# A change to a kernel

A Trainium2 kernel in Tile. Each change is traced through the code before it is run; then its result is given, and at the end why.

## The inputs

From the reference program:

~~~python
D_MODEL = 1024
BATCH = 1
SEQ = 256
DEPTH = 1
GRID_W = 64
CTX_LEN = 256
N_MOD = 6
EPS = 1e-6
MLA_HEADS = 4
MLA_Q_RANK = 256
MLA_KV_RANK = 128
MLA_NOPE = 128
MLA_ROPE = 64
MLA_V = 128
MLA_QK = MLA_NOPE + MLA_ROPE
ROPE_AXIS = MLA_ROPE // 2
ROPE_BASE = 10000.0
Q_BLOCK = 128
ML_HEADS = 4
ML_QK = 64
ML_V = 128
ML_CHUNK = 64
CONV_W = 3
FGATE_BIAS_LO = 3.0
FGATE_BIAS_HI = 6.0
MLA_COLS = MLA_Q_RANK + MLA_KV_RANK + MLA_ROPE
ML_COLS = 2 * ML_HEADS * ML_QK + 2 * ML_HEADS * ML_V + 4 * ML_HEADS
IN_COLS = MLA_COLS + ML_COLS
MIX_WIDTH = MLA_HEADS * MLA_V + ML_HEADS * ML_V
PEER_HEADS = 8
N_KEYS = 128
N_EXPERTS = N_KEYS * N_KEYS
PEER_DK = 256
PEER_DKH = PEER_DK // 2
PEER_TOPK = 16
PEER_BLOCK = 128
DEPTH_2 = 2
HEAD_DIM = 64
N_ATTN_HEADS = 8
ATTN_WIDTH = N_ATTN_HEADS * HEAD_DIM
DILATED_PATTERNS = ((128, 1), (512, 4), (2048, 16))
ROPE_THETA = 10000.0
NEG_INF = -1e30
N_DELTA_HEADS = 4
DELTA_DK = 128
DELTA_DV = 128
DELTA_K_WIDTH = N_DELTA_HEADS * DELTA_DK
def setup_inputs(seed=0):
    out = dict(first_inputs(seed))
    for name, value in second_inputs(seed + 1).items():
        if name != "x":
            out[name + "_2"] = value
    return out
def setup_inputs(seed=0):
    import zlib
    import numpy as np
    out = dict(_drawn_inputs(seed))
    spreads = {}
    factors = {'g_norm1': 8.0,
     'g_cq': 8.0,
     'g_ckv': 8.0,
     'g_qn': 8.0,
     'g_kn': 8.0,
     'b_igate': 64.0,
     'g_mlstm': 51.064,
     'g_norm2': 22.992,
     'ffn_conv_b_2': 26.751,
     'dn_norm_w_2': 8.0,
     'norm_pre_mix_2': 4.618,
     'norm_post_mix_2': 7.254,
     'norm_pre_ffn_2': 5.313,
     'norm_post_ffn_2': 7.549}
    for name, (base, spread) in spreads.items():
        noise = np.random.default_rng([zlib.crc32(name.encode()), seed]).standard_normal(out[name].shape)
        drawn = base * np.exp(spread * noise) if base else spread * noise
        out[name] = __import__('jax').numpy.asarray(drawn.astype(out[name].dtype))
    for name, factor in factors.items():
        out[name] = (out[name] * factor).astype(out[name].dtype)
    return out
~~~

## The kernel

This version passes the check below. Parts that the changes do not touch are left out, as marked.

~~~python
from contextlib import ExitStack
import ml_dtypes
import numpy as np
import concourse.bass as bass
import concourse.tile as tile
from concourse import mybir
F32 = mybir.dt.float32
F32R = mybir.dt.float32r
BF = mybir.dt.bfloat16
F16 = mybir.dt.float16
U32 = mybir.dt.uint32
AF = mybir.ActivationFunctionType
OP = mybir.AluOpType
AX = mybir.AxisListType
PSUM = bass.MemoryType.PSUM
P = 128
D = 1024
T = 256
KD = D // P
EPS = 1e-6
NEG = -1e30
MLA_H, NOPE, ROPE, QK = 4, 128, 64, 192
ML_H = 4
CH = 32
NB = T // CH
PH, NKEY, TOPK = 8, 128, 16
NJ1 = 36
LAG = 3
WS = 16384.0
PLO = 1000
GR = 82
PD = 1
GD = 0
VP = 3
NE = 1
POOLQ = 3, 7, 11, 15
POOLU = 2, 4, 6, 9, 11, 13, 16, 18, 20, 23, 25, 27, 30, 32, 34
LOS = 4
XY = 2
WARM = 15
WARM2 = 12
DLAG = 4
TAILF = 5
TAILV = 5
NRAW = 6
NWIDE = 40
AVF = 4, 6, 8, 10
TLF = 11, 12, 13, 14, 15, 16
AHEAD = 16
AH, HD = 8, 64
DH = 4
FF = 2816
NFF = FF // P
# ... lines 54 to 99 left out
    rows, cols = tt // 64, tt % 64
# ... lines 101 to 137 left out
def _fm2(w, cols):
    return np.concatenate([_fm(w, cols[:P]).reshape(P, -1), _fm(w, cols[P:]).reshape(P, -1)], 1)
def _fm(w, cols):
    w = np.asarray(w)[:, cols]
    return np.ascontiguousarray(w.reshape(-1, P, w.shape[1]).transpose(1, 0, 2))
def _col(v):
    return np.asarray(v).reshape(-1, P).T
# ... lines 145 to 151 left out
    wa = g["w_ada"][0]
# ... lines 153 to 171 left out
    eu = g["expert_u"][0].reshape(P, 64, 2, KD, P)
# ... lines 173 to 176 left out
    def add(name, m):
        VEC[name] = (sum(x.shape[1] for x in cols), m.shape[1])
        cols.append(m)
# ... lines 180 to 205 left out
        def add2(name, m):
            VEC2[name] = (sum(x.shape[1] for x in cols), m.shape[1])
            cols.append(m)
# ... lines 209 to 219 left out
class Split:
    def __init__(self, hi, lo):
        self.hi, self.lo = hi, lo
    def __getitem__(self, i):
        return Split(self.hi[i], self.lo[i])
    def r(self, pat, **k):
        return Split(self.hi.rearrange(pat, **k), self.lo.rearrange(pat, **k))
class Kern:
    def __init__(self, nc, tc, I, out, dbg=None):
        self.nc, self.tc, self.I, self.out = nc, tc, I, out
        self.dbg = dbg or {}
        self.mods = {}
        self.spool = None
        self.wide = None
    def bank(self, shape=(P, 512)):
        return self.ps.tile([P, 512], F32, tag="b", name="b")
    def mm3(self, out, L, R, start, stop):
        mm = self.nc.tensor.matmul
        mm(out, L.hi, R.hi, start=start, stop=False, skip_group_check=True)
        mm(out, L.hi, R.lo, start=False, stop=False, skip_group_check=True)
        self.lastmm = mm(out, L.lo, R.hi, start=False, stop=stop, skip_group_check=True)
    def mm(self, out, l, r, start=True, stop=True):
        self.nc.tensor.matmul(out, l, r, start=start, stop=stop, skip_group_check=True)
    def split(self, src, shape, hi="act", lo="dve"):
        d = self.SS(shape)
        self.split_into(d, src, hi, lo)
        return d
    def split_into(self, dst, src, hi="act", lo="dve"):
        nc = self.nc
        if hi == "act":
            nc.scalar.activation(dst.hi, src, AF.Copy)
        else:
            nc.vector.tensor_copy(dst.hi, src)
        e = nc.vector if lo == "dve" else nc.gpsimd
        e.tensor_tensor(dst.lo, src, dst.hi.bitcast(F32), op=OP.subtract)
    def v(self, name, i=0, n=1):
        o, m = VEC[name]
        return self.vec[:, o + i:o + i + n]
    def raw(self, src, i=0, k=1, n=1024):
        raw = self.wpool.tile([P, 1040], F32, tag="raw", name="raw", bufs=NRAW)[:, :n]
        self.nc.sync.dma_start(raw, src[:, i * n:(i + 1) * n])
        return raw if k == 1 else raw.rearrange("p (k c) -> p k c", k=k)
    def wtile(self, n):
        pool, bufs = self.spool or (self.wpool, 2)
        h = pool.tile([P, 1024], F32R, tag="wh", name="wh", bufs=bufs)
        l = pool.tile([P, 1024], F32R, tag="wl", name="wl", bufs=bufs)
        return Split(h, l)[:, :n]
    def wsplit(self, src, n=1024, **kw):
        s = self.wtile(n)
        if len(src.shape) == 3:
            s = s.r("p (k c) -> p k c", k=src.shape[1])
        self.split_into(s, src, **kw)
        return s
    def wtail(self, src):
        out = []
        for hf in range(2):
            out.append(self.SS([P, 512], "wt"))
            self.split_into(out[hf], src[:, hf * 512:(hf + 1) * 512])
        return out
    def finish(self, acc, parts):
        for b in range(2):
            for hf in range(2):
                for n, (a, w) in enumerate(parts):
                    self.mm3(acc[2 * b + hf], a[:, b * P:(b + 1) * P], w[hf], False, n == len(parts) - 1)
    def upmm(self, w, hT, out):
        for k in range(KD):
            self.mm3(out, w[:, k], hT[k], k == 0, k == KD - 1)
        return out
    def stack(self, pieces):
        n = len(pieces) * P
        out = [self.SS([P, 2, n], "st") for _ in range(KD // 2)]
        for i, src in enumerate(pieces):
            for k2, d in enumerate(out):
                self.split_into(d[:, :, i * P:(i + 1) * P], src[:, 2 * k2:2 * k2 + 2])
        return out
    def stacked(self, ws, hT, b, toks):
        pts, n = [self.bank() for _ in ws], 2 * P
        self.rowmm([(pt[:, :n], [w[k // 2][:, k % 2] for k in range(KD)]) for w, pt in zip(ws, pts)], hT, b)
        yield
        for pt in pts:
            toks.append(self.S([P, n], name="tok"))
            self.nc.scalar.activation(toks[-1], pt[:, :n], AF.Copy)
        yield
    def rowmm(self, sums, hT, b):
        o = slice(b * P, (b + 1) * P)
        for out, w in sums:
            for k in range(KD):
                self.mm(out, hT[k].hi[:, o], w[k].hi, k == 0, False)
                self.mm(out, hT[k].hi[:, o], w[k].lo, False, False)
        for out, w in sums:
            for k in range(KD):
                self.mm(out, hT[k].lo[:, o], w[k].hi, False, k == KD - 1)
    def unstack(self, toks, out):
        for b, t in enumerate(toks):
            for i in range(2):
                self.nc.tensor.transpose(out[:, i * T + b * P:i * T + (b + 1) * P], t[:, i * P:(i + 1) * P], self.ident)
    def warm(self, n):
        pw = self.bank()
        for _ in range(n):
            self.mm(pw[:, :P], self.ident, self.ident)
    def row_sums(self, out, i, n, t):
        self.mm(out[:n, :t.shape[1]], self.pick[:, 7 - i:7 - i + n], t, start=(i == 0), stop=(i == n - 1))
    def row_cols(self, out, rows):
        n, m = rows.shape
        r = self.S([n, m], name="rc")
        self.nc.scalar.activation(r, rows, AF.Copy)
        self.cols_of(out, r)
    def cols_of(self, out, r):
        n, m = r.shape
        for b in range(m // P):
            self.mm(out[:, b * n:(b + 1) * n], r[:, b * P:(b + 1) * P], self.ident[:n, :n])
    def rsqrt(self, a):
# ... lines 332 to 341 left out
        self.last = v.scalar_tensor_tensor(r, u, 5.266789859856189, q, op0=OP.add, op1=OP.mult)
        return r
    def rsqrt_cols(self, src, n, scale):
        a = self.S([P, n], name="rqa")
        self.nc.vector.tensor_scalar(a, src, scale, EPS, op0=OP.mult, op1=OP.add)
        return self.rsqrt(a)
    def bcast_row(self, out, col, start=True):
        self.mm(out, col.to_broadcast([P, P]), self.ident, start=start)
    def dump(self, name, ap):
        if name in self.dbg:
            if isinstance(ap, list):
                for i in range(4):
                    self.nc.sync.dma_start(self.dbg[name][:, i // 2, i % 2 * 512:(i % 2 + 1) * 512], ap[i])
            else:
                self.nc.sync.dma_start(self.dbg[name], ap)
    def S(self, shape, dt=F32, name="t"):
        n = (2 if dt in (BF, F16) else 4) * int(np.prod(shape[1:]))
        if self.wide is not None and 1024 < n <= 2080:
            return self.wide.tile(list(shape), dt, tag="w", name=name, bufs=NWIDE)
        c = min(c for c in self.classes if n <= c)
        return self.pool.tile(list(shape), dt, tag=f"c{c}", name=name, bufs=self.classes[c])
    def pair(self):
        t = self.R((P, 2, T), F32R)
        return Split(t[:, 0], t[:, 1])
    def SS(self, shape, name="s"):
        return Split(self.S(shape, F32R, name + "h"), self.S(shape, F32R, name + "l"))
    def build(self):
        nc, tc, I = self.nc, self.tc, self.I
        with ExitStack() as es:
            cp = self.cp = es.enter_context(tc.tile_pool(name="cp", bufs=1))
            self.vec = cp.tile(list(I["vec"].shape), F32, name="vec")
            self.ident = cp.tile([P, P], F32, name="ident")
            self.eps = cp.tile([P, 1], F32, name="eps")
            self.ones = cp.tile([P, P], F32, name="ones")
            nc.vector.memset(self.eps, EPS)
            nc.vector.memset(self.ones, 1.0)
            self.half = cp.tile([P, 2], F32, name="half")
            nc.vector.memset(self.half, 0.0)
            self.pick = cp.tile([P, 15], F32, name="pick")
# ... lines 381 to 386 left out
            self.rp = es.enter_context(tc.tile_pool(name="rp", bufs=1, side="right", reuse_waits="tile"))
            self.xpool = ExitStack()
            self.x = self.xpool.enter_context(tc.tile_pool(name="xx", bufs=1, side="right")).tile([P, 2, D], F32, name="x")
            self.X = [self.x[:, b, h * 512:(h + 1) * 512] for b in range(2) for h in range(2)]
            self.ps = es.enter_context(tc.tile_pool(name="ps", bufs=8, space=PSUM, reuse_waits="tile"))
            self.wpool = es.enter_context(tc.tile_pool(name="wp", bufs=2, reuse_waits="tile"))
            acc = self.peer(*self.block1())
            self.block2(acc)
    def R(self, shape=(P, 512), dt=F32):
        return self.rp.tile(list(shape), dt, tag="r", name="r", bufs=8)
    def block1(self):
        nc, tc, I = self.nc, self.tc, self.I
        H = ExitStack()
        hpool = H.enter_context(tc.tile_pool(name="hp", bufs=1, side="right"))
        early = ExitStack()
        epool = early.enter_context(tc.tile_pool(name="ep", bufs=1))
# ... lines 403 to 405 left out
        cx = epool.tile([P, 2, D], F32, name="cx")
        src = [cx[:, 0], cx[:, 1], self.x[:, 0], self.x[:, 1]]
# ... lines 408 to 411 left out
        s2 = self.S([P, KD, 2], name="s2")
        nc.scalar.activation(s2, cc, AF.Silu)
        self.s2 = self.cp.tile([P, KD, 32], F32, name="s2p")
# ... lines 415 to 417 left out
        for i in range(4):
            junk = epool.tile([P, D], BF, tag="junk", name="junk", bufs=2)
# ... lines 420 to 424 left out
        mod = self.mods[0] = self.cp.tile([P, 16, 2], F32, name="mod0")
        a1 = self.S([P, KD, 2], name="a1")
        LAT = slice(T, 512)
        pkv, pkr, pcq = [self.bank() for _ in range(3)]
        bg = self.cp.tile([P, 16], F32, name="bg")
        hT, ws = [], []
# ... lines 431 to 446 left out
                nc.vector.tensor_tensor(half[:, m], pv[:, 0, m], self.v("b_ada", 8 * m + c).to_broadcast([P, 2]),
                                        op=OP.add)
                nc.vector.tensor_tensor(mod[:, 8 * m + c], pv[:, 1, m], half[:, m], op=OP.add)
            nc.vector.tensor_scalar(a1[:, c], mod[:, 8 + c], 1.0, self.v("g1", c), op0=OP.add, op1=OP.mult)
        def feature(c):
# ... lines 452 to 454 left out
            h = Split(self.R(dt=F32R), hpool.tile([P, 512], F32R, name=f"hTl{c}"))
            h32 = epool.tile([P, 512], F32, tag="h32", name="h32", bufs=3)
# ... lines 457 to 465 left out
        def latents(c):
            for w, o in ws[:2]:
                self.mm3(o, w[:, c], hT[c], c == 0, c == KD - 1)
        def weight(i, f, o):
            w = self.SS([P, 1024], "w1").r("p (k c) -> p k c", k=KD)
            self.split_into(w, self.raw(I["w1"][i], f, KD))
            ws.append((w, o))
# ... lines 473 to 490 left out
        self.pool = b1.enter_context(tc.tile_pool(name="b1", bufs=1, reuse_waits="tile"))
        self.classes = {128: 36, 512: 6, 1024: 18, 2048: 16, 4096: 8, 8192: 4}
        def proj(i, f, sl, out, w=None):
            if w is None:
                w = self.wsplit(self.raw(I["w1"][i], f, KD))
            for k in range(KD):
                self.mm3(out, w[:, k], hT[k][:, sl], k == 0, k == KD - 1)
        mix = self.SS([P, 8, T], "mix")
        ml = {}
        def lane_in():
# ... lines 501 to 531 left out
            def values():
                vS = ml["v"] = self.S([P, 4, 512], name="vS")
                pvs = [self.bank() for _ in range(4)]
                for hf in range(2):
                    for k2 in range(2):
                        w = self.wsplit(self.raw(I["w1"][4 + hf], k2, 2))
                        for i in range(4):
                            for k in range(2):
                                kk = hf * 4 + k2 * 2 + k
                                self.mm3(pvs[i], hT[kk][:, i * P:(i + 1) * P], w[:, k], kk == 0, kk == KD - 1)
                        yield
# ... lines 543 to 545 left out
            def forget():
                ml["dec"] = yield from self.decays(gate)
            yield from self.glanes(forget(), values())
            og = ml["og"] = self.S([P, ML_H, T], name="og")
            for hf in range(2):
                po = self.bank()
                for f in range(2):
                    proj(6 + hf, f, LAT, po[:, f * T:(f + 1) * T])
                    yield
                nc.scalar.activation(og[:, 2 * hf:2 * hf + 2], po.rearrange("p (f t) -> p f t", f=2), AF.Sigmoid)
            for h in range(ML_H):
                nc.vector.tensor_scalar(og[:, h], og[:, h], self.v("gml", h), None, op0=OP.mult)
            yield
        def lane():
            yield from lane_in()
            H.close()
            late = ExitStack()
            self.lp = late.enter_context(tc.tile_pool(name="lp", bufs=1, side="right", reuse_waits="tile"))
            yield from self.mlstm(ml, mix, half)
            late.close()
        def ada():
            for part in (1, 2):
                for _ in self.ada_steps(part):
                    yield
                    yield
        ys = []
        def project(k2):
            for k in range(2):
                w = self.wsplit(self.raw(I["w_out"][k2], k))
                kk = 2 * k2 + k
                for i in range(4):
                    b, hf = divmod(i, 2)
                    self.mm3(ys[i], mix[:, kk, b * P:(b + 1) * P], w[:, hf * 512:(hf + 1) * 512], kk == 0, kk == 7)
                yield
        def half():
            ys.extend(self.bank() for _ in range(4))
            yield from project(0)
            yield from project(1)
        self.lanes(self.mla(pkv, pkr, pcq, mix), lane(), ada())
        self.dump("mixh", mix.hi.bitcast(F32))
        self.dump("mixl", mix.lo.bitcast(F32))
        gb = self.row(self.mods[1], 0, [self.R() for _ in range(2)])
        parts = []
        for k2 in (2, 3):
            for k in range(2):
                w = self.SS([P, D], "wt")
                self.split_into(w, self.raw(I["w_out"][k2], k))
                parts.append((mix[:, 2 * k2 + k], [w[:, :512], w[:, 512:]]))
        self.finish(ys, parts)
        b1.close()
        return ys, gb
    def row(self, mod, m0, gb):
        for hf in range(2):
            pb = self.bank()
            for i in range(4):
                self.bcast_row(pb[:, i * P:(i + 1) * P], mod[:, m0 + hf * 4 + i, 0:1])
            self.nc.scalar.activation(gb[hf], pb, AF.Copy)
        return gb
    def join(self, ys, row, post, out=None, scale=None, bias=None, pair=None, early=None):
        nc = self.nc
        hT = None if out is not None else [pair() for _ in range(KD)]
        def squares(src):
            ss = self.S([P, 2], name="jss")
            for hf in range(2):
                self.mark = nc.scalar.activation(self.S([P, 512], BF, name="jj"), src[hf], AF.Square,
                                                 scale=1.0 / 32.0, accum_out=ss[:, hf:hf + 1])
            return ss
        def rs_of(ss):
            a = self.S([P, 1], name="jtt")
            nc.vector.tensor_scalar(a, ss[:, 0:1], ss[:, 1:2], EPS, op0=OP.add, op1=OP.add)
            return self.rsqrt(a)
        def update(b):
            y, xs, ts = ys[2 * b:2 * b + 2], self.X[2 * b:2 * b + 2], []
            if post:
                ss = squares(y)
            for hf in range(2):
                ts.append(self.S([P, 512], name="jt"))
                nc.vector.tensor_tensor(ts[hf], y[hf], row[hf], op=OP.mult)
            if post:
                rs = rs_of(ss)
            yield
            for hf in range(2):
                if post:
                    self.last = nc.vector.scalar_tensor_tensor(xs[hf], ts[hf], rs, xs[hf], op0=OP.mult, op1=OP.add)
                else:
                    self.last = nc.vector.tensor_tensor(xs[hf], ts[hf], xs[hf], op=OP.add)
                if out is not None:
                    nc.sync.dma_start(out[b * P:(b + 1) * P, hf * 512:(hf + 1) * 512], xs[hf])
            yield
        def norm(b):
            rs = rs_of(squares(self.X[2 * b:2 * b + 2]))
            yield
            dgs.append(self.S([P, P], name="jdg"))
            self.mark = nc.scalar.activation(dgs[b], self.ident, AF.Copy, scale=rs)
            yield
        def features(b):
            xs, o, low = self.X[2 * b:2 * b + 2], slice(b * P, (b + 1) * P), []
            for c in range(KD):
                pt = self.bank()[:, :P]
                self.mm(pt, xs[c // 4][:, c % 4 * P:(c % 4 + 1) * P], dgs[b])
                self.mark = nc.scalar.activation(hT[c].hi[:, o], pt, AF.Copy if bias is None else AF.Identity,
                                                 bias=0.0 if bias is None else bias[:, c:c + 1],
                                                 scale=scale[:, c:c + 1])
                low.append(pt)
            yield
            for c, pt in enumerate(low):
                if c == LOS:
                    yield
                hi, lo = hT[c].hi[:, o], hT[c].lo[:, o]
                if bias is None:
                    nc.vector.scalar_tensor_tensor(lo, pt, scale[:, c:c + 1], hi.bitcast(F32),
                                                   op0=OP.mult, op1=OP.subtract)
                else:
                    h32 = self.S([P, P], name="h32")
                    nc.vector.tensor_scalar(h32, pt, scale[:, c:c + 1], bias[:, c:c + 1], op0=OP.mult, op1=OP.add)
                    nc.vector.tensor_tensor(lo, h32, hi.bitcast(F32), op=OP.subtract)
            yield
        after = self.tc.issue_after
        dgs = []
        u0, u1, n0, n1, f0, f1 = update(0), update(1), norm(0), norm(1), features(0), features(1)
        next(u0)
        next(u0)
        if out is not None:
            with after(self.last.ins):
                next(u1)
                next(u1)
            return None
        next(n0)
        with after(self.last.ins), after(self.mark.ins):
            next(u1)
        with after(self.mark.ins):
            next(n0)
        next(u1)
        with after(self.last.ins):
            next(f0)
            if early is not None:
                next(f0)
                e = early(hT)
            else:
                self.warm(WARM)
            with after(self.mark.ins):
                next(n1)
        if early is None:
            for _ in f0:
                pass
        else:
            with after(self.last.ins):
                for _ in f0:
                    pass
            next(e)
            with after(self.last.ins), after(self.mark.ins):
                next(e)
        next(n1)
        for _ in f1:
            pass
        return hT
    def peer(self, ys, gb):
        nc, tc, I = self.nc, self.tc, self.I
        st = ExitStack()
        pool = st.enter_context(tc.tile_pool(name="pe", bufs=1, reuse_waits="tile"))
        a2 = pool.tile([P, KD], F32, name="a2")
        nc.vector.scalar_tensor_tensor(a2, self.mods[2][:, 0:8, 0], 1.0, self.v("g2", 0, 8), op0=OP.add, op1=OP.mult)
        pre = self.wsplit(self.raw(I["w_pq"][0], 0, KD))
        nt = ExitStack()
        self.pool = nt.enter_context(tc.tile_pool(name="nt", bufs=1, side="right", reuse_waits="tile"))
        self.classes = {128: 24, 512: 4, 1024: 4, 2048: 4}
        hT = self.join(ys, gb, False, scale=a2, bias=self.mods[1][:, 8:16, 0], pair=self.pair)
        self.dump("x1", self.x)
        xs = nc.dram_tensor("x_wait", [P, 2 * D], F32).ap()
        for i in range(4):
            nc.sync.dma_start(xs[:, i * 512:(i + 1) * 512], self.X[i])
        nt.close()
        self.xpool.close()
        IJ = pool.tile([P, 2, T], F16, name="IJ")
        W2 = pool.tile([P, 2, T], F16, name="W2")
        io32 = pool.tile([P, P], F32, name="io32")
        nc.sync.dma_start(io32, I["iota"])
        iota = pool.tile([P, P, 4], F16, name="iota")
        nc.vector.tensor_copy(iota, io32[:, :, None].to_broadcast([P, P, 4]))
        g1s = st.enter_context(tc.tile_pool(name="g1", bufs=1, reuse_waits="tile"))
        H1 = g1s.tile([P, NJ1, T], F32, name="H1")
        tk = ExitStack()
        tp = tk.enter_context(tc.tile_pool(name="tk", bufs=1, reuse_waits="tile"))
        def up(j, lo):
            w = self.wsplit(self.raw(I["eu"][j // 2], j % 2), lo=lo).r("p (k c) -> p k c", k=KD)
            return self.upmm(w, hT, self.bank()[:, :T])
        def first():
            for j in range(NJ1):
                pa = up(j, "pool" if j in POOLU else "dve")
                self.last = self.lastmm
                nc.scalar.activation(H1[:, j], pa, AF.Gelu)
                yield
        skey = tp.tile([P, 16, NKEY], F32, name="skey")
        nc.sync.dma_start(skey, I["skey"])
        SV = tp.tile([P, 2, 2 * PH, TOPK], F32, name="SV")
        SI = tp.tile([P, 2, 2 * PH, TOPK], U32, name="SI")
        def second():
            ch = self.choose(tp, SV, SI, IJ, W2)
            for hp in range(16):
                w = pre
                if hp:
                    w = self.wsplit(self.raw(I["w_pq"][hp // 2], hp % 2, KD), lo="pool" if hp in POOLQ else "dve")
                pq = self.bank()
                for k in range(KD):
                    self.mm3(pq[:, :T], w[:, k], hT[k], k == 0, k == KD - 1)
                q = tp.tile([P, T], F32, tag="pq", name="pq", bufs=2)
                nc.scalar.activation(q, pq[:, :T], AF.Copy)
                yield
                sc = self.bank()
                for b in range(2):
                    self.mm(sc[:, b * P:(b + 1) * P], q[:, b * P:(b + 1) * P], skey[:, hp])
                for b in range(2):
                    o = (hp % 2, hp // 2 * 2 + b)
                    self.top16(tp, sc[:, b * P:(b + 1) * P], SV[:, o[0], o[1]], SI[:, o[0], o[1]])
                if hp % 2:
                    yield
                    next(ch)
                if hp % 4 == 3:
                    yield
                    next(ch)
                    yield
                    next(ch)
            next(ch)
            self.rest = ch
        self.spool = tp, 4
        self.lanes(second(), first())
        with self.tc.issue_after(self.last.ins):
            for _ in self.rest:
                pass
# ... lines 775 to 779 left out
        g2s = g2.enter_context(tc.tile_pool(name="g2", bufs=1, reuse_waits="tile"))
        H2 = g2s.tile([P, NKEY - NJ1, T], F32, name="H2")
        K1 = lambda shape, dt: pool.tile(shape, dt, tag="k2", name="k1", bufs=6)
        def Hj(j):
            return H1[:, j] if j < NJ1 else H2[:, j - NJ1]
        pend, cols, toks = [], NJ1, 0
        def drain():
            nonlocal toks
            pg, ts = pend.pop(0)
            pv = pg.rearrange("p (t j) -> p j t", t=4)
            nc.vector.scalar_tensor_tensor(H1[:, :, ts], pv[:, :NJ1], 1.0 / WS, H1[:, :, ts], op0=OP.mult, op1=OP.mult)
            m = cols - NJ1
            if m:
                nc.vector.scalar_tensor_tensor(H2[:, :m, ts], pv[:, NJ1:cols], 1.0 / WS, H2[:, :m, ts],
                                               op0=OP.mult, op1=OP.mult)
            if cols < NKEY:
                nc.scalar.activation(H2[:, m:, ts], pv[:, cols:], AF.Copy, scale=1.0 / WS)
            toks = ts.stop
        def prepare(t0):
            ts = slice(t0, t0 + 4)
            B = [P, P, 4]
            oo = pool.tile([P, 2, P, 4], F16, tag="k2", name="oo", bufs=6)
            ow = pool.tile([P, 2, P, 4], F16, tag="k2", name="ow", bufs=6)
            for i in (1, 0):
                nc.vector.tensor_tensor(oo[:, i], iota, IJ[:, i, None, ts].to_broadcast(B), op=OP.is_equal)
            for h in range(2):
                nc.gpsimd.tensor_tensor(ow[:, h], oo[:, 1], W2[:, h, None, ts].to_broadcast(B), op=OP.mult)
            ready.append((oo, ow, ts))
        def group():
            oo, ow, ts = ready.pop(0)
            pg = self.bank()
            for i in range(4):
                for h in range(2):
                    self.mm(pg[:, i * P:(i + 1) * P], oo[:, 0, :, i], ow[:, h, :, i], start=h == 0, stop=h == 1)
            pend.append((pg, ts))
            if len(pend) > LAG:
                drain()
        order = list(range(NJ1, NKEY)) + list(range(NJ1))
        parted = []
        def part(j):
            hb = K1([P, 2, T], F32R)
            hh = Split(hb[:, 0], hb[:, 1])
            self.split_into(hh, Hj(j))
            parted.append(hh)
        n, ready = 0, []
        for j in range(NJ1, NKEY):
            while n < 64 and n * GR < (j + 1 - NJ1 - GD) * 64:
                prepare(4 * n)
                n += 1
            pa = up(j, "dve" if j % PLO else "pool")
            if toks:
                ga = K1([P, T], F32)
                nc.scalar.activation(ga[:, :toks], pa[:, :toks], AF.Gelu)
                nc.vector.tensor_tensor(Hj(j)[:, :toks], ga[:, :toks], Hj(j)[:, :toks], op=OP.mult)
            if toks < T:
                nc.scalar.activation(Hj(j)[:, toks:], pa[:, toks:], AF.Gelu)
            cols = j + 1
            while len(ready) > (PD if n < 64 else 0):
# ... lines 838 to 843 left out
        self.X = [self.R() for _ in range(4)]
# ... lines 845 to 847 left out
        for n, j in enumerate(order):
            if j == 0:
                g2.close()
                self.wide = self.wpools.enter_context(tc.tile_pool(name="wd", bufs=1, side="right",
# ... lines 852 to 869 left out
    def top16(self, tp, src, val, idx):
        nc = self.nc
        n = src.shape[1]
        m = tp.tile([P, n], F32, tag=f"tm{n}", name="tm", bufs=2)
        nc.vector.max(val[:, 0:8], src)
        nc.vector.max_index(idx[:, 0:8], val[:, 0:8], src)
        nc.vector.match_replace(m, val[:, 0:8], src, -3.0e38)
        nc.vector.max(val[:, 8:16], m)
        nc.vector.max_index(idx[:, 8:16], val[:, 8:16], m)
    def choose(self, tp, SV, SI, IJ, W2):
        nc = self.nc
        n = 4 * TOPK
        io32 = tp.tile([P, TOPK, n], F16, name="io32")
        io16 = tp.tile([P, TOPK], F32, name="io16")
        nc.sync.dma_start(io16, self.I["iota"][:, 0:TOPK])
        nc.vector.tensor_copy(io32, io16[:, :, None].to_broadcast([P, TOPK, n]))
        best = tp.tile([P, 2 * PH, TOPK], F32, name="best")
        pos = tp.tile([P, 2 * PH, TOPK], U32, name="pos")
        ijw = tp.tile([P, 3, 2, PH, TOPK], F32, name="ijw")
# ... lines 889 to 892 left out
        T2 = lambda nm, dt=F32, m=1: tp.tile([P, m, n] if m > 1 else [P, n], dt, tag=nm, name=nm, bufs=2)
        v = nc.vector
        for h in range(PH):
            cand = tp.tile([P, 2, o], F32, tag="cand", name="cand", bufs=2)
            hb = slice(2 * h, 2 * h + 2)
            for a0, a1, w, at in stairs:
                B = [P, 2, a1 - a0, w]
# ... lines 900 to 925 left out
            sif = tp.tile([P, 2 * TOPK, 4], F16, tag="sif", name="sif", bufs=2)
            v.tensor_copy(sif.rearrange("p (q c) g -> p q g c", q=2), SI[:, :, hs])
            yield
            eq = tp.tile([P, 2, TOPK, n], F16, tag="eq", name="eq", bufs=1)
            B = [P, 2, TOPK, n]
# ... lines 931 to 941 left out
        B = [P, 2 * PH, TOPK]
        e = tp.tile(B, F32, name="ex")
        nc.vector.tensor_tensor(e, best, best[:, :, 0:1].to_broadcast(B), op=OP.subtract)
        nc.scalar.activation(e, e, AF.Exp)
        sm = tp.tile([P, 2 * PH], F32, name="sm")
        nc.vector.tensor_reduce(sm, e, axis=AX.X, op=OP.add)
        rc = tp.tile([P, 2 * PH], F32, name="rc")
# ... lines 949 to 953 left out
        for b in range(2):
# ... lines 955 to 960 left out
            hi = tp.tile([P, P], F32, tag="whi", name="whi", bufs=2)
# ... lines 962 to 965 left out
    def glanes(self, *gens):
        gens = list(gens)
        while gens:
            for g in list(gens):
                try:
                    next(g)
                except StopIteration:
                    gens.remove(g)
            yield
    def lanes(self, *gens):
        for _ in self.glanes(*gens):
            pass
    def pipe(self, units, depth=1):
        live = []
        for u in units:
            live.append(u)
            next(u)
            yield
            if len(live) > depth:
                for _ in live.pop(0):
                    yield
        for u in live:
            for _ in u:
                yield
    def ada_steps(self, part):
        nc = self.nc
        pa = self.bank()
        for k in range(KD):
            for j in range(4):
                if j % 2 == 0:
                    wa = self.raw(self.I["w_ada"][part - 1, k], j // 2)
                nc.tensor.matmul(pa[32 * j:32 * j + 32], self.s2[:, k], wa[:, j % 2 * 512:(j % 2 + 1) * 512],
                                 start=(k == 0), stop=(k == KD - 1), tile_position=(0, 32 * j),
                                 skip_group_check=True)
            yield
        rows = self.cp.tile([P, 512], F32, tag="arow", name="arow")
        nc.scalar.activation(rows, pa, AF.Copy)
        pt = self.bank()
        for q in range(4):
            nc.tensor.transpose(pt[:, q * P:(q + 1) * P], rows[:, q * P:(q + 1) * P], self.ident)
        mod = self.cp.tile([P, 16, 2], F32, name=f"mod{part}")
        pv = pt.rearrange("p (q j r) -> p j q r", q=4, j=4)
        bias = self.v("b_ada", part * 16, 16).rearrange("p (j q) -> p j q", j=4)
        mv = mod.rearrange("p (j q) c -> p j q c", j=4)
        for c in range(2):
            nc.vector.tensor_tensor(mv[:, :, :, c], pv[:, :, :, c], bias, op=OP.add)
        self.mods[part] = mod
        yield
    def decays(self, gate):
        nc, I = self.nc, self.I
        mseq = self.S([P, 14 * P], name="mseq")
        nc.sync.dma_start(mseq, I["mseq"])
        pm = self.S([P, 12 * NB], name="pm")
        nc.sync.dma_start(pm, I["pm"])
# ... lines 1020 to 1031 left out
        nc.scalar.activation(t[3], t[2], AF.Ln)
        nc.vector.scalar_tensor_tensor(t[4], t[2], -1.0, t[1], op0=OP.add, op1=OP.subtract)
        nc.vector.reciprocal(t[5], t[2])
        nc.vector.tensor_tensor(t[4], t[4], t[5], op=OP.mult)
        nc.vector.tensor_tensor(t[3], t[3], t[4], op=OP.subtract)
        lf = self.S(sh, name="lfr")
        nc.vector.scalar_tensor_tensor(lf, z, 0.0, t[3], op0=OP.min, op1=OP.subtract)
        yield
        ig = gate[:, :, 0:8]
# ... lines 1041 to 1093 left out
    def mlstm(self, ml, mix, half):
# ... lines 1095 to 1098 left out
        def unit(h, blk):
# ... lines 1100 to 1102 left out
            S = self.bank()
# ... lines 1104 to 1121 left out
            for d in range(2):
                E = Dms[d]
# ... lines 1124 to 1133 left out
            if blk == 0:
                PTs[h] = [self.lp.tile([P, 4, T], F32, tag="PT", name="PT", bufs=4) for d in range(2)]
            PT = PTs[h]
# ... lines 1137 to 1151 left out
        yield from self.pipe([unit(h, blk) for h in range(ML_H) for blk in range(2)])
# ... lines 1153 to 1167 left out
        yield from self.glanes(tail(), half())
    def transpose_scaled(self, Pm, col, dst, tq, alt=False):
        nc = self.nc
        n = Pm.shape[1] // P
# ... lines 1172 to 1175 left out
        pt = self.bank()
        for sc in range(n):
            nc.tensor.transpose(pt[:, sc * P:(sc + 1) * P], Pm[:, sc * P:(sc + 1) * P], self.ident)
        pv = pt[:, :n * P].rearrange("p (s t) -> p s t", s=n)
# ... lines 1180 to 1183 left out
    def rope(self, t, n, tab, perm):
        nc = self.nc
        pr = self.bank()
        self.mm(pr[:, :n], perm, t)
        sw = self.S([P, n], name="sw")
        nc.vector.tensor_tensor(sw, pr[:, :n], tab[:, n:], op=OP.mult)
        nc.vector.tensor_tensor(t, t, tab[:, :n], op=OP.mult)
        nc.vector.tensor_tensor(t, t, sw, op=OP.add)
    def mla(self, pkv, pkr, pcq, mix):
        nc, I = self.nc, self.I
# ... lines 1194 to 1206 left out
        nc.scalar.activation(ckv, pkv, AF.Copy, scale=self.v("gckv"))
# ... lines 1208 to 1305 left out
        def unit(h, blk):
# ... lines 1307 to 1314 left out
            S = self.bank()
# ... lines 1316 to 1328 left out
            PT = PTs[h]
# ... lines 1330 to 1337 left out
        yield from self.pipe([unit(h, blk) for h in range(MLA_H) for blk in range(2)])
    def v2(self, name, i=0, n=1):
        o, m = VEC2[name]
        return self.vec2[:, o + i:o + i + n]
    def block2(self, ys):
        nc, tc, I = self.nc, self.tc, self.I
        st = ExitStack()
        self.pool = st.enter_context(tc.tile_pool(name="b2", bufs=1, reuse_waits="tile"))
        self.classes = {128: 40, 512: 8, 1024: 34, 4096: 3}
        row, post = self.gb, False
        K = self.K = {}
        for l in range(2):
            self.vec2 = self.pool.tile(list(I[f"vec2{l}"].shape), F32, tag="vec2", name="vec2", bufs=2)
# ... lines 1351 to 1357 left out
    def post_row(self, l, i):
        t = self.S([P, D], name="post")
        self.nc.sync.dma_start(t, self.I[f"post{l}"][i:i + 1, :].to_broadcast([P, D]))
        return [t[:, :512], t[:, 512:]]
    def const(self, name):
        if name not in self.K:
            t = self.K[name] = self.pool.tile(list(self.I[name].shape), F32, name="k" + name)
            self.nc.sync.dma_start(t, self.I[name])
        return self.K[name]
    def values_piece(self, l):
        sb = self.raw(self.I[f"wv{l}"], len(self.avw) // 2, 2, 1040)
        for k in range(2):
            self.avw.append(self.split(sb[:, k], [P, 520]))
    def mixer(self, l, ys, row, post):
        nc, tc, I = self.nc, self.tc, self.I
        pre = self.wsplit(self.raw(I[f"wi{l}"][0], 0, KD))
# ... lines 1374 to 1376 left out
        def values(hT, b):
            pv, h = [self.bank() for _ in range(2)], 260
            self.rowmm([(pv[i][:, :h], [w[:, i * h:(i + 1) * h] for w in avw]) for i in range(2)], hT, b)
            yield
            nc.vector.tensor_copy(gate[:, b], pv[1][:, 512 - h:h])
            nc.scalar.activation(av[:, b, :h], pv[0][:, :h], AF.Copy)
            nc.scalar.activation(av[:, b, h:], pv[1][:, :512 - h], AF.Copy)
            yield
        hT = self.join(ys, row, post, scale=self.v2("npm", 0, 8), pair=lambda: self.SS([P, T], "h"),
                       early=lambda hT: values(hT, 0))
        self.dump(f"xi{l}", self.X)
        def proj(i, f, out, w=None):
            if w is None:
                w = self.wsplit(self.raw(I[f"wi{l}"][i], f, KD), lo="pool" if f else "dve")
            self.upmm(w, hT, out)
        for _ in values(hT, 1):
# ... lines 1393 to 1431 left out
    def project(self, l, k2, mix, out):
        for k in range(2):
            w = self.wsplit(self.raw(self.I[f"wo{l}"][k2], k))
            kk = 2 * k2 + k
            for i in range(4):
                b, hf = divmod(i, 2)
                self.mm3(out[i], mix[kk][:, b * P:(b + 1) * P], w[:, hf * 512:(hf + 1) * 512], kk == 0, kk == 7)
            yield
    def attn(self, l, av, proj, mix, out):
# ... lines 1441 to 1458 left out
        PT = {}
        def unit(pr, blk):
# ... lines 1461 to 1463 left out
            E = self.S([P, 2, T], name="aE")
            for a in range(2):
                S = self.bank()
# ... lines 1467 to 1503 left out
        yield from self.glanes(heads(1), self.pipe([unit(pr, blk) for pr in range(2) for blk in range(2)], 2))
        out.extend(self.bank() for _ in range(4))
        yield from self.glanes(self.pipe([unit(pr, blk) for pr in range(2, 4) for blk in range(2)], 2),
                               self.project(l, 0, mix, out))
        for _ in range(XY):
            yield
        yield from self.project(l, 1, mix, out)
    def delta(self, c, gate, zg, mix):
# ... lines 1512 to 1515 left out
        W = lambda n, s=[P, 4, P]: self.S(s, name=n)
# ... lines 1517 to 1610 left out
        QK = decT
# ... lines 1612 to 1644 left out
        for lev in range(1, 7):
            Z = []
# ... lines 1647 to 1688 left out
        R = W("dR")
# ... lines 1690 to 1722 left out
        for i in range(2):
# ... lines 1724 to 1731 left out
            yield
    def ffn(self, l, ys, row):
        nc, I = self.nc, self.I
        def piece(f, g):
            return self.raw(I[f"fi{l}"][f], g, KD)
        ws, toks = [self.stack([piece(f, g) for g in range(2)]) for f in range(NE)], ([], [])
        hT = self.join(ys, row, True, scale=self.v2("npf", 0, 8), pair=lambda: self.SS([P, T], "h"),
                       early=lambda hT: self.stacked(ws, hT, 0, toks[0]))
        for _ in self.stacked(ws, hT, 1, toks[1]):
            pass
        self.dump(f"xm{l}", self.X)
        def up(f):
            pu = self.bank()
            if f < NE:
                self.unstack([t[f] for t in toks], pu)
            for g in range(2 if f >= NE else 0):
                with self.tc.issue_after(self.mark.ins):
                    w = self.wsplit(piece(f, g))
                self.upmm(w, hT, pu[:, g * T:(g + 1) * T])
            u = self.S([P, 2, T], name="u")
            for g in range(2):
                i = g * NFF + f
                src = pu[:, g * T:(g + 1) * T]
                nc.scalar.activation(u[:, g], src, AF.Identity, scale=self.v2("fc", 2 * 44 + i), bias=self.v2("fb", i))
                for j in (1, 2):
                    nc.vector.scalar_tensor_tensor(u[:, g, j:], src[:, :T - j], self.v2("fc", (2 - j) * 44 + i),
                                                   u[:, g, j:], op0=OP.mult, op1=OP.add)
            nc.scalar.activation(u[:, 0], u[:, 0], AF.Gelu_apprx_tanh)
            nc.gpsimd.tensor_tensor(u[:, 0], u[:, 0], u[:, 1], op=OP.mult)
            return self.split(u[:, 0], [P, T])
        acc = []
        def down(f, a):
            w = self.wsplit(self.raw(I[f"fo{l}"][f // 2], f % 2))
            for i in range(4):
                b, hf = divmod(i, 2)
                self.mm3(acc[i], a[:, b * P:(b + 1) * P], w[:, hf * 512:(hf + 1) * 512], f == 0, False)
        pend, tail = [], []
        def ahead(n):
            while len(tail) < min(n, TAILF):
                f = NFF - TAILF + len(tail)
                tail.append(self.wtail(self.raw(I[f"fo{l}"][f // 2], f % 2)))
# ... lines 1773 to 1787 left out
_OUT = ((1, T, D), "float32")
def kernel(**inputs):
    import concourse.bacc as bacc
    from concourse.bass_utils import run_bass_kernel_spmd
    arrays = host(inputs)
    nc = bacc.Bacc("TRN2", target_bir_lowering=False, num_devices=1)
    I = {k: nc.dram_tensor("in_" + k, v.shape, mybir.dt.from_np(v.dtype), kind="ExternalInput").ap()
         for k, v in arrays.items()}
    out = nc.dram_tensor("out_0_dram", _OUT[0], mybir.dt.from_np(np.dtype(_OUT[1])), kind="ExternalOutput").ap()
    with tile.TileContext(nc) as tc:
        Kern(nc, tc, I, out).build()
    r = run_bass_kernel_spmd(nc, [{"in_" + k: v for k, v in arrays.items()}], core_ids=[0])
    return r.results[0]["out_0_dram"]
~~~

## The check

Each version is built for the chip and then run in the instruction-level simulator with its race detector on. The run must end, and the outputs must be finite and agree with the reference within bounds. A version can fail by a data race, a semaphore race, a deadlock, NaN or inf, wrong values, a read of memory that it has not written, or a refusal by the build. The simulator fills memory that was never written with NaN and refuses most reads of bytes that still belong to an earlier tile. Tile gives a tile its slot at its first write; tiles of one tag take their slots in the order in which the code first writes them, while other ready work may be reordered; a deadlock over slots is found when the kernel is built.

## Change 1, to the kernel above

~~~diff
--- before.py
+++ after.py
@@ -564,8 +564,8 @@
             yield from self.mlstm(ml, mix, half)
             late.close()
         def ada():
-            for part in (1, 2):
-                for _ in self.ada_steps(part):
+            for steps in (self.ada_steps(1), self.ada_half(0)):
+                for _ in steps:
                     yield
                     yield
         ys = []
@@ -601,7 +601,7 @@
                 self.bcast_row(pb[:, i * P:(i + 1) * P], mod[:, m0 + hf * 4 + i, 0:1])
             self.nc.scalar.activation(gb[hf], pb, AF.Copy)
         return gb
-    def join(self, ys, row, post, out=None, scale=None, bias=None, pair=None, early=None):
+    def join(self, ys, row, post, out=None, scale=None, bias=None, pair=None, early=None, fill=None):
         nc = self.nc
         hT = None if out is not None else [pair() for _ in range(KD)]
         def squares(src):
@@ -670,6 +670,8 @@
                 next(u1)
                 next(u1)
             return None
+        if fill is not None:
+            return self.join_filled(hT, scale, bias, fill, u1, n0, n1, dgs)
         next(n0)
         with after(self.last.ins), after(self.mark.ins):
             next(u1)
@@ -699,6 +701,59 @@
         for _ in f1:
             pass
         return hT
+    def join_filled(self, hT, scale, bias, fill, u1, n0, n1, dgs):
+        nc, after = self.nc, self.tc.issue_after
+        pts = []
+        def turn(b):
+            xs = self.X[2 * b:2 * b + 2]
+            for g in range(2):
+                pts.append(self.bank())
+                for i in range(4):
+                    c = 4 * g + i
+                    self.mm(pts[-1][:, i * P:(i + 1) * P], xs[g][:, i * P:(i + 1) * P], dgs[b])
+        def src(b, c):
+            return pts[2 * b + c // 4][:, c % 4 * P:(c % 4 + 1) * P]
+        def upper(b, cs):
+            for c in cs:
+                self.mark = nc.scalar.activation(hT[c].hi[:, b * P:(b + 1) * P], src(b, c), AF.Identity,
+                                                 bias=bias[:, c:c + 1], scale=scale[:, c:c + 1])
+        def lower(b, cs=range(KD)):
+            o = slice(b * P, (b + 1) * P)
+            for c in cs:
+                h32 = self.S([P, P], name="h32")
+                self.last = nc.vector.tensor_scalar(h32, src(b, c), scale[:, c:c + 1], bias[:, c:c + 1],
+                                                    op0=OP.mult, op1=OP.add)
+                nc.gpsimd.tensor_tensor(hT[c].lo[:, o], h32, hT[c].hi[:, o].bitcast(F32), op=OP.subtract)
+        next(n0)
+        with after(self.last.ins), after(self.mark.ins):
+            next(u1)
+        with after(self.mark.ins):
+            next(n0)
+        next(u1)
+        turn(0)
+        upper(0, range(3))
+        with after(self.last.ins), after(self.mark.ins):
+            next(n1)
+        for _ in range(4):
+            next(fill)
+        with after(self.mark.ins):
+            upper(0, range(3, 6))
+        with after(self.last.ins):
+            lower(0, range(6))
+        with after(self.mark.ins):
+            next(n1)
+        turn(1)
+        with after(self.mark.ins):
+            upper(0, range(6, 8))
+            last = self.last
+            with after(last.ins):
+                lower(0, range(6, 8))
+            upper(1, range(KD))
+        for _ in range(4):
+            next(fill)
+        with after(self.last.ins):
+            lower(1)
+        return hT
     def peer(self, ys, gb):
         nc, tc, I = self.nc, self.tc, self.I
         st = ExitStack()
@@ -706,10 +761,19 @@
         a2 = pool.tile([P, KD], F32, name="a2")
         nc.vector.scalar_tensor_tensor(a2, self.mods[2][:, 0:8, 0], 1.0, self.v("g2", 0, 8), op0=OP.add, op1=OP.mult)
         pre = self.wsplit(self.raw(I["w_pq"][0], 0, KD))
+        pre2 = self.wsplit(self.raw(I["eu"][0], 0)).r("p (k c) -> p k c", k=KD)
+        fill = self.ada_half(1)
         nt = ExitStack()
         self.pool = nt.enter_context(tc.tile_pool(name="nt", bufs=1, side="right", reuse_waits="tile"))
         self.classes = {128: 24, 512: 4, 1024: 4, 2048: 4}
-        hT = self.join(ys, gb, False, scale=a2, bias=self.mods[1][:, 8:16, 0], pair=self.pair)
+        hT = self.join(ys, gb, False, scale=a2, bias=self.mods[1][:, 8:16, 0], pair=self.pair,
+                       fill=fill)
+        marks = self.mark.ins, self.last.ins
+        def behind(n, make):
+            if n > 3:
+                return make()
+            with self.tc.issue_after(marks[0]), self.tc.issue_after(marks[1]):
+                return make()
         self.dump("x1", self.x)
         xs = nc.dram_tensor("x_wait", [P, 2 * D], F32).ap()
         for i in range(4):
@@ -721,13 +785,17 @@
         io32 = pool.tile([P, P], F32, name="io32")
         nc.sync.dma_start(io32, I["iota"])
         iota = pool.tile([P, P, 4], F16, name="iota")
-        nc.vector.tensor_copy(iota, io32[:, :, None].to_broadcast([P, P, 4]))
+        with self.tc.issue_after(marks[1]):
+            nc.vector.tensor_copy(iota, io32[:, :, None].to_broadcast([P, P, 4]))
         g1s = st.enter_context(tc.tile_pool(name="g1", bufs=1, reuse_waits="tile"))
         H1 = g1s.tile([P, NJ1, T], F32, name="H1")
         tk = ExitStack()
         tp = tk.enter_context(tc.tile_pool(name="tk", bufs=1, reuse_waits="tile"))
         def up(j, lo):
-            w = self.wsplit(self.raw(I["eu"][j // 2], j % 2), lo=lo).r("p (k c) -> p k c", k=KD)
+            w = pre2
+            if j:
+                w = behind(j, lambda: self.wsplit(self.raw(I["eu"][j // 2], j % 2), lo=lo))
+                w = w.r("p (k c) -> p k c", k=KD)
             return self.upmm(w, hT, self.bank()[:, :T])
         def first():
             for j in range(NJ1):
@@ -744,7 +812,8 @@
             for hp in range(16):
                 w = pre
                 if hp:
-                    w = self.wsplit(self.raw(I["w_pq"][hp // 2], hp % 2, KD), lo="pool" if hp in POOLQ else "dve")
+                    w = behind(hp, lambda: self.wsplit(self.raw(I["w_pq"][hp // 2], hp % 2, KD),
+                                                       lo="pool" if hp in POOLQ else "dve"))
                 pq = self.bank()
                 for k in range(KD):
                     self.mm3(pq[:, :T], w[:, k], hT[k], k == 0, k == KD - 1)
@@ -757,9 +826,12 @@
                 for b in range(2):
                     o = (hp % 2, hp // 2 * 2 + b)
                     self.top16(tp, sc[:, b * P:(b + 1) * P], SV[:, o[0], o[1]], SI[:, o[0], o[1]])
+                if hp == 3:
+                    next(fill)
                 if hp % 2:
                     yield
-                    next(ch)
+                    with self.tc.issue_after(marks[1]):
+                        next(ch)
                 if hp % 4 == 3:
                     yield
                     next(ch)
@@ -803,7 +875,7 @@
             for i in (1, 0):
                 nc.vector.tensor_tensor(oo[:, i], iota, IJ[:, i, None, ts].to_broadcast(B), op=OP.is_equal)
             for h in range(2):
-                nc.gpsimd.tensor_tensor(ow[:, h], oo[:, 1], W2[:, h, None, ts].to_broadcast(B), op=OP.mult)
+                nc.vector.tensor_tensor(ow[:, h], oo[:, 1], W2[:, h, None, ts].to_broadcast(B), op=OP.mult)
             ready.append((oo, ow, ts))
         def group():
             oo, ow, ts = ready.pop(0)
@@ -1011,6 +1083,30 @@
             nc.vector.tensor_tensor(mv[:, :, :, c], pv[:, :, :, c], bias, op=OP.add)
         self.mods[part] = mod
         yield
+    def ada_half(self, hf):
+        nc = self.nc
+        n = 2 * P
+        pa = self.bank()
+        for k in range(KD):
+            wa = self.raw(self.I["w_ada"][1, k], hf)
+            for j in range(4):
+                nc.tensor.matmul(pa[32 * j:32 * j + 32, :n], self.s2[:, k], wa[:, j * n:(j + 1) * n],
+                                 start=(k == 0), stop=(k == KD - 1), tile_position=(0, 32 * j),
+                                 skip_group_check=True)
+            yield
+        rows = self.cp.tile([P, 512], F32, tag="arow", name="arow")[:, :n]
+        nc.scalar.activation(rows, pa[:, :n], AF.Copy)
+        pt = self.bank()
+        for q in range(2):
+            nc.tensor.transpose(pt[:, q * P:(q + 1) * P], rows[:, q * P:(q + 1) * P], self.ident)
+        if hf == 0:
+            self.mods[2] = self.cp.tile([P, 16, 2], F32, name="mod2")
+        pv = pt[:, :n].rearrange("p (q j r) -> p j q r", q=2, j=4)
+        bias = self.v("b_ada", 32 + 8 * hf, 8).rearrange("p (j q) -> p j q", j=4)
+        mv = self.mods[2][:, 8 * hf:8 * hf + 8].rearrange("p (j q) c -> p j q c", j=4)
+        for c in range(2):
+            nc.vector.tensor_tensor(mv[:, :, :, c], pv[:, :, :, c], bias, op=OP.add)
+        yield
     def decays(self, gate):
         nc, I = self.nc, self.I
         mseq = self.S([P, 14 * P], name="mseq")
~~~

### Trace

1. The diff, hunk by hunk.
   - `ada`: part 2 becomes `ada_half(0)`.
   - `join` gains `fill` and branches to `join_filled`.
   - `join_filled` is new: banks of tag "b" in `pts`, `h32` tiles of class 512 in `nt`, `hT` pairs of tag "r", the subtract on gpsimd.
   - `peer`: `pre2` (tags "wh"/"wl"), `fill = self.ada_half(1)`, `marks`, `behind`, and an ordering block round the `iota` copy.
   - `up`: j = 0 takes `pre2`; other j go through `behind`.
   - `second`: `behind` for hp > 0, `next(fill)` at hp 3, an ordering block round `next(ch)`.
   - `prepare`: the `ow` product moves to VectorE.
   - `ada_half` is new: bank `pa`, "raw" tiles, "arow", bank `pt`, `mods[2]`.

2. Indices of `ada_half`. The old code reads 2048 columns per k as j*512 + q*128, chunk 4j+q. The new code takes `raw(self.I["w_ada"][1, k], hf)`, columns hf*1024 to hf*1024+1023, and `wa[:, j * n:(j + 1) * n]` with n = 256. Group j, block q is chunk 8hf+2j+q. For hf=1, j=3, q=1 that is chunk 15, columns 1920 to 2047. The transposed free index is q*128+32j+r, which "(q j r)" with q=2, j=4 splits with r=32. `mv` puts it at 8hf+2j+q, and the bias is `v("b_ada", 32 + 8 * hf, 8)`, last index 47 of the 48 that three parts use. All three agree.

3. Accumulation in `pa`. Are the bits right when four groups share a bank? Group j writes partitions 32j to 32j+31, one quadrant each, with start at k=0 only. The Trainium skill's PSUM page makes the cleared region bank × written quadrants, so groups in different quadrants are independent. Columns 256 to 511 are never read: the copy is `pa[:, :n]`, and `rows` is cut to `[:, :n]`. All 128 partitions are written before that copy.

4. Generator counts. `ada_half` yields eight times in the k loop and once at the end. `ada()` runs it to exhaustion inside `lanes`, so `mods[2]` exists before `peer` reads `[:, 0:8, 0]`. The fill takes 4 + 4 steps in `join_filled`, k = 0 to 7, and the ninth at `if hp == 3` copies, transposes and writes columns 8 to 15. Does anything read those columns sooner? The omitted lines in `peer` all lie after `lanes(second(), first())`, and the printed earlier read is `0:8` only. With hf=1 no new tile replaces `mods[2]`. The bare `next` at hp 3 ends at the last yield, so no StopIteration arises.

5. PSUM slots, eight of tag "b". At `peer`, `ys` holds 4. Order of first writes: `turn(0)` takes 2 (6 held), `pa` 1 (7), `turn(1)` 2 (9 counted). Can the ninth obtain a slot? The `ys` banks are last read by the `ts` multiplications in `update(0)` and `update(1)`, both coded before `turn(0)`. They need only `gb` and the sums, so four banks return. After the join `pa` alone stays held until hp 3, while `pq`, `sc` and `up` banks rotate through seven. At hp 3, `pt` needs one more and each holder is released by an earlier-coded read. No cycle.

6. Four products per bank in `turn`. `mm` defaults to start and stop, so each clears bits of the shared bank. None accumulates, and the page says only bits are cleared, so earlier columns keep their data. `src(b, c)` gives bank 2b+c//4: c=5, b=1 is bank 3, columns 128 to 255, the same place `turn` writes with g=1, i=1. ACT reads in `upper` and DVE reads in `lower` hit one bank; Tile serializes two engines on one bank of a tile, which closes the collision question.

7. `h32` and `jdg` share class 512 with 4 slots. First writes: dgs[0], h32 for c 0..5, dgs[1], h32 for c 6,7, then eight more. Does dgs[1] wait on something later? It waits for a slot freed by a gpsimd subtract of c ≤ 5, which needs `hi` from `upper(0, range(3))` and `upper(0, range(3, 6))`, both coded earlier. dgs[0] is freed by `turn(0)`. For the last trips, h32 for b=1, c=7 waits on subtracts at c ≤ 6 of b=1, with `upper(1, range(KD))` coded before. No cycle.

8. The "r" tag: `gb` holds 2 of 8, and the hT pairs 0..5 fill 6. Pairs 6 and 7 need `gb` released, whose last read is `next(u1)`, before `turn(0)`. The block is cleared.

9. Ordering blocks. Could an edge point forward? Each names an instruction already traced: `self.last` after the first `next(n1)` is the rsqrt result, so `lower(0, range(6))` follows it; `last = self.last` is then lower(0,5); `marks` are upper(1,7) and lower(1,7). Edges bind only instructions on the same engine, and all run backward in code. No `with` spans a yield. Ordering-only edges replace no data wait: a reused `h32` slot still awaits its Pool reader.

10. Legality and data of `lower`. VectorE reads one PSUM tensor and two [P,1] F32 scalars, and writes SBUF. gpsimd then subtracts with all operands in SBUF: `h32`, `hT[c].hi` as F32, and `.lo` as F32R out, the form of `split_into`. `hi` for each c is written by `upper` before `lower` in code: 0..5, then 6,7, then all of b=1. Value: scale·x + bias − hi, as in `features`. `bias` is given, so Identity is right.

11. "raw" has 6 slots: `pre`, `pre2` and fill k=0..3 fill it. k=4 needs `pre`'s raw, freed by its split into "wh"/"wl". Those have 2 slots, for `pre` and `pre2`; earlier holders are block 1 weights whose matmuls are coded before. Does another user want "wh" of `wpool` meanwhile? `self.spool = tp, 4` precedes every further `wsplit`, and the fill uses no "wh". hp 0 consumes `pre`, and `up(0)` consumes `pre2`, the same `I["eu"][0], 0` slice. `up` is called with j=0 only once, in `first`; the later loop starts at 36. No hold is circular.

12. Pool lifetime. `nt.close()` and `xpool.close()` come while the fill is suspended. The fill touches `cp`, `wpool` and `ps` only. Readers of `x` (`turn(1)`, the squares, the `x_wait` stores) are traced before the close. "arow" has one slot, freed by the preceding half's transposes. Space: `mod2` keeps its size, and `pre2` uses an existing slot.

13. `ow` on VectorE: F16 SBUF inputs, both from partition 0, output F16; it is legal, and `oo[:, 1]` is written first on the same engine with Tile's wait.

14. Weighing. No fault was met. The riskiest new access is the long-held `pa` bank beside four `pts` banks; the `ts` multiplications coded before `turn(0)` free the needed slots. Next is the late half of `mods[2]`, closed by `next(fill)` at hp 3 lying before every reader that can exist in the omitted lines. The forecast is that the version passes; the remaining risk is in the omitted lines and builder details.

Verdict before the run: it passes the check (chance of passing: 89 in 100).

### Result

The version passed the check. It also gave the right result on a Trainium2 chip.

## Why change 1 passed

A near version read memory that it had not written, or went out of bounds:

~~~text
RuntimeError: Attempt to read data for sbuf tensor r_2428 (id: 433) accessed memory that's potentially conflicting with
  - r_2315 (line 396, 
~~~

From that version to this one:

~~~diff
--- before.py
+++ after.py
@@ -718,7 +718,7 @@
                 self.mark = nc.scalar.activation(hT[c].hi[:, b * P:(b + 1) * P], src(b, c), AF.Identity,
                                                  bias=bias[:, c:c + 1], scale=scale[:, c:c + 1])
-        def lower(b):
+        def lower(b, cs=range(KD)):
             o = slice(b * P, (b + 1) * P)
-            for c in range(KD):
+            for c in cs:
                 h32 = self.S([P, P], name="h32")
                 self.last = nc.vector.tensor_scalar(h32, src(b, c), scale[:, c:c + 1], bias[:, c:c + 1],
@@ -740,5 +740,5 @@
             upper(0, range(3, 6))
         with after(self.last.ins):
-            lower(0)
+            lower(0, range(6))
         with after(self.mark.ins):
             next(n1)
@@ -746,4 +746,7 @@
         with after(self.mark.ins):
             upper(0, range(6, 8))
+            last = self.last
+            with after(last.ins):
+                lower(0, range(6, 8))
             upper(1, range(KD))
         for _ in range(4):
~~~

The pass holds most narrowly at the order of the two halves of each `hT` pair. `lower` runs `nc.gpsimd.tensor_tensor(hT[c].lo[:, o], h32, hT[c].hi[:, o].bitcast(F32), op=OP.subtract)`, so `upper(0, ...)` must already have written `hT[c].hi` for that c. When the first `lower` is written, `upper` has covered c = 0 to 5 only.

`lower(0, range(6))` stops there. Then `upper(0, range(6, 8))` comes before `lower(0, range(6, 8))`.

The near version called `lower(0)` over all eight c at that point. For c = 6 and 7 the subtract read `hi` bytes that nothing had written under the new tile, and Tile orders only accesses the code has already written. The refusal names `r_2428` in conflict with `r_2315`, two tiles of the eight-slot tag "r". Likely `r_2428` is `hT[6]`, and `r_2315` is the slot's earlier owner, perhaps a `gb` tile. The message is cut and does not name them by role.

The deciding rule comes from the code and the checker's stated rule: a read must follow, in code order, the write of those same bytes, or it meets bytes that were never written or that still belong to an earlier tile, and the simulator refuses most reads of the latter.

The trace in hindsight. The forecast was right. Step 10 decided it: it lists `hi` as written by `upper` before `lower` for "0..5, then 6,7, then all of b=1", the order the near version broke. Recounted: columns 1920 to 2047 and chunk 15, eight k steps plus a ninth, nine banks counted of which four `ys` banks return, two `gb` tiles plus six pairs in eight "r" slots. Step 14 ranked the `pa` bank as the riskiest access, while the near run points to the access of step 10. Step 4 rests partly on omitted `peer` lines, placed after `lanes(second(), first())`. The result settles the doubts on slots, banks and the late half of `mods[2]`; the chip run agrees.

To carry over. When a loop that produces two halves of one tile is cut into index ranges, list for each index the write of the half that is read and check that it precedes the read in code order. Do this above all for the last indices of a range that the producer has not yet reached.
